# A change to a kernel

A Trainium2 kernel in Tile for eight cores. Each change is traced through the code before it is run; then its result is given, and at the end why.

## The inputs

From the reference program:

~~~python
D_MODEL = 1024
BATCH = 1
SEQ = 512
DEPTH = 2
CHUNK = 64
Q_BLOCK = 128
N_MIXERS = 2
N_CONV_LAYERS = (DEPTH + 1) // 2
N_ATTN_LAYERS = DEPTH // 2
CONV_WIDTH = 31
N_HEADS = 8
HEAD_DIM = D_MODEL // N_HEADS // 2
V_DIM = 2 * HEAD_DIM
N_GROUPS = 4
EXPERTS_PER_GROUP = 8
N_EXPERTS = N_GROUPS * EXPERTS_PER_GROUP
TOP_K = 2
D_EXPERT = D_MODEL // 2
ROW_BLOCK = 256
EPS = 1e-6
kernel_name = "hybrid_conv_diffattn_hmoe"
_drawn_inputs = setup_float32
def setup_float32(seed: int = 0) -> dict:
    key = jax.random.key(0)
    ks = iter(jax.random.split(key, 32))
    f32 = jnp.float32
    def nrm(shape, scale):
        return jax.random.normal(next(ks), shape, f32) * scale
    def gain(shape):
        return 1.0 + nrm(shape, 0.02)
    D, NC, NA = D_MODEL, N_CONV_LAYERS, N_ATTN_LAYERS
    return {
        "x": nrm((BATCH, SEQ, D), 1.0),
        "norm1_g": gain((DEPTH, D)),
        "norm2_g": gain((DEPTH, D)),
        "conv_w_in": nrm((NC, D, 2 * D), D ** -0.5),
        "conv_b_in": nrm((NC, 2 * D), 0.02),
        "conv_dw": nrm((NC, CONV_WIDTH, D), CONV_WIDTH ** -0.5),
        "conv_dw_b": nrm((NC, D), 0.02),
        "conv_ln_g": gain((NC, D)),
        "conv_ln_b": nrm((NC, D), 0.02),
        "conv_w_out": nrm((NC, D, D), D ** -0.5),
        "conv_b_out": nrm((NC, D), 0.02),
        "attn_w_qkv": nrm((NA, D, 3 * D), D ** -0.5),
        "attn_q_g": gain((NA, HEAD_DIM)),
        "attn_k_g": gain((NA, HEAD_DIM)),
        "attn_lq1": nrm((NA, HEAD_DIM), 0.1),
        "attn_lk1": nrm((NA, HEAD_DIM), 0.1),
        "attn_lq2": nrm((NA, HEAD_DIM), 0.1),
        "attn_lk2": nrm((NA, HEAD_DIM), 0.1),
        "attn_subln_g": gain((NA, V_DIM)),
        "attn_w_o": nrm((NA, D, D), D ** -0.5),
        "moe_w_grp": nrm((DEPTH, D, N_GROUPS), D ** -0.5),
        "moe_b_grp": nrm((DEPTH, N_GROUPS), 0.01),
        "moe_w_exp": nrm((DEPTH, D, N_EXPERTS), D ** -0.5),
        "moe_b_exp": nrm((DEPTH, N_EXPERTS), 0.01),
        "moe_w1": nrm((DEPTH, N_EXPERTS, D, D_EXPERT), D ** -0.5),
        "moe_w3": nrm((DEPTH, N_EXPERTS, D, D_EXPERT), D ** -0.5),
        "moe_w2": nrm((DEPTH, N_EXPERTS, D_EXPERT, D), D_EXPERT ** -0.5),
    }
def setup_float32(seed=0):
    import zlib
    import numpy as np
    out = dict(_drawn_inputs(seed))
    spreads = {}
    factors = {'attn_q_g': 4.045,
     'attn_k_g': 3.078,
     'attn_lq1': 5.234,
     'attn_subln_g': 2.832,
     'moe_b_grp': 8.0,
     'moe_b_exp': 3.95}
    for name, (base, spread) in spreads.items():
        noise = np.random.default_rng([zlib.crc32(name.encode()), seed]).standard_normal(out[name].shape)
        drawn = base * np.exp(spread * noise) if base else spread * noise
        out[name] = __import__('jax').numpy.asarray(drawn.astype(out[name].dtype))
    for name, factor in factors.items():
        out[name] = (out[name] * factor).astype(out[name].dtype)
    return out
def setup_inputs():
    return {k: jnp.asarray(v).astype(jnp.bfloat16) for k, v in setup_float32(0).items()}
~~~

## The kernel

This version passes the check below. Parts that the changes do not touch are left out, as marked.

~~~python
import math
import concourse.bass as bass
import concourse.tile as tile
from concourse import mybir
from concourse.kernels.custom_comms.mesh import (
    tile_mesh_allgather_device,
    tile_mesh_alltoall_device,
)
F32 = mybir.dt.float32
BF = mybir.dt.bfloat16
FH = mybir.dt.float16
I32 = mybir.dt.int32
AF = mybir.ActivationFunctionType
OP = mybir.AluOpType
AX = mybir.AxisListType
E8 = ("core_a", "core_b", "hbm")
GROUPS = [list(range(8))]
EPS = 1e-6
LAM_INIT = 0.8 - 0.6 * math.exp(-0.3)
ENGINES = [getattr(mybir.EngineType, n) for n in ("Pool", "Activation", "PE", "DVE", "SP")]
CW = 31
NDVE = 8
CAP = 64
D = 1024
K8 = 8
def input_shard_spec():
    return {
        "moe_w1": (None, E8, None, None),
        "moe_w3": (None, E8, None, None),
        "moe_w2": (None, E8, None, None),
        "conv_dw": (None, None, E8),
        "conv_dw_b": (None, E8),
    }
SET_EXP = "natural_log_exp_and_others"
SET_SILU = "silu_and_others"
SET_SIG = "sigmoid_and_others"
class Act:
    def __init__(self, tc):
        self.tc, self.nc = tc, tc.nc
        self.since, self.pre = [], None
    def _order(self, a, b):
        self.tc.add_manual_dep(
            a.ins,
            b.ins.name,
            mybir.DependencyInfo(mybir.DependencyClass.NoSync, mybir.DependencyReason.DATA),
            reason="activation table",
        )
    def table(self, name):
        i = self.nc.scalar.preload_act_table_set(name)
        for p in self.since + ([self.pre] if self.pre is not None else []):
            self._order(i, p)
        self.since, self.pre = [], i
    def fence(self):
        self.since, self.pre = [], None
    def _add(self, i):
        if self.pre is not None:
            self._order(i, self.pre)
        self.since.append(i)
        return i
    def activation(self, *a, **k):
        return self._add(self.nc.scalar.activation(*a, **k))
    def copy(self, *a, **k):
        return self._add(self.nc.scalar.copy(*a, **k))
class Kern:
    def __init__(self, tc, ins, outs):
        self.tc, self.nc, self.ins, self.out = tc, tc.nc, ins, outs[0]
        self.act = Act(tc)
        self.wq = []
    def ps(self, shape, dt=F32, name="p"):
        return self.psA.tile(shape, dt, tag="p", name=name)
    def pss(self, shape, dt=F32, name="s"):
        return self.psB.tile(shape, dt, tag="s", bufs=1, name=name)
    def rstd(self, out, ss, n):
        nc = self.nc
        lt = self.tmp.tile(list(out.shape), F32, tag="lnt%d" % out.free_size(), name="lnt")
        self.act.activation(lt[:], ss, AF.Ln, bias=self.eps[: out.shape[0], :], scale=1.0 / n)
        self.act.activation(out, lt[:], AF.Exp, scale=-0.5)
    def warm(self, src, n, after=None):
        for i in range(n):
            m = self.nc.tensor.matmul(self.wps[:, 0 : src.free_size()], self.ones128[:], src, start=True, stop=True)
            if after is not None:
                self.order(m, after)
    def order(self, a, b):
        self.tc.add_manual_dep(
            a.ins,
            b.ins.name,
            mybir.DependencyInfo(mybir.DependencyClass.NoSync, mybir.DependencyReason.DATA),
            reason="order",
        )
    def build(self):
        tc, nc, ins = self.tc, self.nc, self.ins
        from contextlib import ExitStack
        with ExitStack() as st:
            P = lambda name, bufs: st.enter_context(tc.sbuf_pool(name=name, bufs=bufs))
# ... lines 95 to 100 left out
            self.wps = self.psB.tile([128, 512], F32, tag="warm", name="wps")
# ... lines 102 to 106 left out
    def setup(self):
        tc, nc, ins = self.tc, self.nc, self.ins
        c = self.const
        scr = self.wpool.tile([128, 12288], BF, tag="w", name="scr")
# ... lines 111 to 113 left out
        sa = self.big.tile([128, 4096], BF, tag="a8", bufs=1, name="sa")
        sb = self.big.tile([128, 4096], BF, tag="b8", bufs=1, name="sb")
# ... lines 116 to 122 left out
        self.junk = self.big.tile([128, 2, D], BF, tag="xg", name="junk")
# ... lines 124 to 127 left out
        def ident(dt, name):
            t = c.tile([128, 128], dt, name=name)
            nc.gpsimd.memset(t[:], 1.0)
            nc.gpsimd.affine_select(
                out=t[:], in_=t[:], compare_op=OP.is_equal, fill=0.0, base=0, pattern=[[-1, 128]], channel_multiplier=1
            )
            return t
        self.ones128 = c.tile([128, 128], BF, name="ones128")
        nc.vector.memset(self.ones128[:], 1.0 / 128)
        self.zero = c.tile([128, 512], BF, name="zero")
        nc.vector.memset(self.zero[:], 0.0)
        self.warm(self.zero[:], 5)
        self.id_bf = ident(BF, "id_bf")
        rows = self.rows = c.tile([128, 128], BF, name="rows")
        rowb = self.rowb = c.tile([128, 128], BF, name="rowb")
        nc.vector.memset(rows[:], 0.0)
        nc.vector.memset(rowb[:], 0.0)
        r = lambda ap: ap.rearrange("(k p) -> k p", p=128)
        g = nc.gpsimd
        a = nc.scalar
        a.dma_start(out=rows[0:8, :], in_=r(ins["norm1_g"][0, :]))
        a.dma_start(out=rows[26:57, :], in_=ins["conv_dw"][0, :, :])
        a.dma_start(out=rows[57:58, :], in_=ins["conv_dw_b"][0:1, :])
        nc.sync.dma_start(out=rowb[24:25, :], in_=ins["conv_b_in"][0:1, bass.ds(pid * 128, 128)])
        nc.sync.dma_start(out=rowb[25:26, :], in_=ins["conv_b_in"][0:1, bass.ds(pid * 128 + 1024, 128)])
        self.id_f = ident(F32, "id_f")
        g.dma_start(out=rowb[8:16, :], in_=r(ins["conv_ln_g"][0, :]))
        g.dma_start(out=rowb[16:24, :], in_=r(ins["conv_ln_b"][0, :]))
        for i in range(2):
            g.dma_start(out=rowb[58:59, i * 64 : i * 64 + 64], in_=ins["attn_q_g"][0:1, :])
            g.dma_start(out=rowb[59:60, i * 64 : i * 64 + 64], in_=ins["attn_k_g"][0:1, :])
        g.dma_start(out=rowb[60:61, :], in_=ins["attn_subln_g"][0:1, :])
        self.w_in = self.big.tile([128, K8, 256], BF, tag="Y", name="w_in")
        wv = ins["conv_w_in"][0].rearrange("(k p) n -> p k n", p=128)
        pida = nc.scalar.partition_id()
        nc.scalar.dma_start(out=self.w_in[:, :, 128:256], in_=wv[:, :, bass.ds(pida * 128 + 1024, 128)])
        nc.scalar.dma_start(out=self.w_in[:, :, 0:128], in_=wv[:, :, bass.ds(pida * 128, 128)])
        self.xo = c.tile([128, 512], BF, name="xo")
        for h in range(2):
# ... lines 167 to 170 left out
        self.w_out = self.big.tile([128, K8, D], BF, tag="wo", name="w_out")
        for k in range(K8):
            self.wload(self.w_out[:, k, :], ins["conv_w_out"][0, k * 128 : k * 128 + 128, :])
        def bc(vec, name):
            t = c.tile([128, 512], BF, name=name)
            for h in range(2):
                nc.gpsimd.dma_start(
                    out=t[h * 64 : h * 64 + 64, :],
                    in_=vec[:, h * 512 : h * 512 + 512].to_broadcast([64, 512]),
                )
            return t
        self.b_out = bc(ins["conv_b_out"][0:1, :], "b_out")
        self.g2 = [bc(ins["norm2_g"][l : l + 1, :], "g2_%d" % l) for l in range(2)]
        self.g1 = bc(ins["norm1_g"][1:2, :], "g1")
        self.wr, self.br = [], []
        for l in range(2):
            w = c.tile([128, K8, 36], BF, name="wr%d" % l)
            nc.gpsimd.dma_start(out=w[:, :, 0:4], in_=ins["moe_w_grp"][l].rearrange("(k p) n -> p k n", p=128))
            nc.gpsimd.dma_start(out=w[:, :, 4:36], in_=ins["moe_w_exp"][l].rearrange("(k p) n -> p k n", p=128))
            b = c.tile([128, 36], BF, name="br%d" % l)
            nc.gpsimd.dma_start(out=b[:, 0:4], in_=ins["moe_b_grp"][l : l + 1, :].to_broadcast([128, 4]))
            nc.gpsimd.dma_start(out=b[:, 4:36], in_=ins["moe_b_exp"][l : l + 1, :].to_broadcast([128, 32]))
            self.wr.append(w)
            self.br.append(b)
        lv = c.tile([128, 4, 64], BF, name="lv")
        for i, n in enumerate(["attn_lq1", "attn_lk1", "attn_lq2", "attn_lk2"]):
            nc.gpsimd.dma_start(out=lv[:, i, :], in_=ins[n][0:1, :].to_broadcast([128, 64]))
        self.lv = lv
        self.wqkv = c.tile([128, K8, 384], BF, name="wqkv")
        self.eps = c.tile([128, 1], F32, name="eps")
        nc.vector.memset(self.eps[:], EPS)
        self.mean_w = c.tile([128, 128], BF, name="mean_w")
        nc.vector.memset(self.mean_w[:], 1.0 / 1024)
        self.id_h = ident(FH, "id_h")
        self.ones_f = c.tile([128, 128], F32, name="ones_f")
        nc.vector.memset(self.ones_f[:], 1.0)
        self.msq_w = c.tile([128, 128], BF, name="msq_w")
        nc.vector.memset(self.msq_w[:], 0.25)
        self.pair = c.tile([128, 128], F32, name="pair")
        idf = self.id_f
        nc.vector.tensor_copy(self.pair[:], idf[:])
        nc.vector.tensor_copy(self.pair[0:64, 64:128], idf[0:64, 0:64])
        nc.vector.tensor_copy(self.pair[64:128, 0:64], idf[64:128, 64:128])
        self.E = c.tile([128, 64], BF, name="E")
        for p0 in (0, 64):
            nc.vector.tensor_copy(self.E[p0 : p0 + 64, :], idf[p0 : p0 + 64, p0 : p0 + 64])
        self.U = c.tile([128, 128], BF, name="U")
        self.ones0 = c.tile([128, 128], BF, name="ones0")
        nc.gpsimd.memset(self.U[:], 1.0)
        for h in range(2):
            s = self.U[:, h * 64 : h * 64 + 64]
            nc.gpsimd.affine_select(
                out=s, in_=s, compare_op=OP.is_ge, fill=0.0, base=-1, pattern=[[1, 64]], channel_multiplier=-1
            )
        nc.vector.memset(self.ones0[0:64, :], 1.0)
        nc.vector.memset(self.ones0[64:128, :], 0.0)
        self.blk64 = c.tile([128, 128], BF, name="blk64")
# ... lines 228 to 230 left out
        self.iota1 = c.tile([128, CAP], FH, name="iota1")
        nc.gpsimd.iota(self.iota1[:], [[1, CAP]], base=1, channel_multiplier=0, allow_small_or_imprecise_dtypes=True)
        self.mL = c.tile([128, 128], BF, name="mL")
        self.mR = c.tile([128, 64], BF, name="mR")
        nc.gpsimd.memset(self.mL[:], 0.0)
        for c0 in range(2):
            nc.gpsimd.memset(self.mL[c0 * 64 : c0 * 64 + 1, 0:64], 1.0)
        nc.gpsimd.memset(self.mR[:], -1e30)
    def wload(self, out, in_, after=None):
        i = self.nc.sync.dma_start(out=out, in_=in_)
        if after is not None:
            self.tc.add_manual_dep(
# ... lines 243 to 247 left out
        elif len(self.wq) >= 4:
            self.tc.add_manual_dep(
# ... lines 250 to 255 left out
    def load_experts(self, l):
        ins = self.ins
        res = []
        for e in range(4):
            w = self.wpool.tile([128, 12288], BF, tag="w", name="w%d%d" % (l, e))
# ... lines 261 to 264 left out
        def chunks():
            for e in range(4):
                for wt, n, step in zip(res[e], ("moe_w1", "moe_w3", "moe_w2"), (2, 2, 1)):
                    src = ins[n][l, e].rearrange("(k p) f -> p k f", p=128)
                    for k in range(0, wt.shape[1], step):
                        after = yield
                        self.wload(wt[:, k : k + step, :], src[:, k : k + step, :], after)
        it = chunks()
        next(it)
        return res, it
    def issue(self, it, n, after=None):
        for _ in range(n):
            try:
                it.send(after)
            except StopIteration:
                return
            after = None
    def conv(self):
        tc, nc, ins = self.tc, self.nc, self.ins
        c, tmp = self.const, self.tmp
# ... lines 285 to 291 left out
        tp = self.pss([128, 128], BF, name="tp")
        lastt = nc.tensor.transpose(tp[:], self.rows[:], self.id_bf[:])
        cols = self.cols = c.tile([128, 128], F32, name="cols")
# ... lines 295 to 301 left out
        NPE = CW - NDVE
        tap2 = c.tile([128, 2, NPE, 2], BF, name="tap2")
# ... lines 304 to 312 left out
        ss = c.tile([128, 4], F32, name="ssx")
        rs = c.tile([128, 4], F32, name="rsx")
        for t in range(4):
            i = self.act.activation(self.junk[:, t % 2, :], self.x_all[:, t, :], AF.Square, accum_out=ss[:, t : t + 1])
            if t == 3:
                self.order(i, self.whi_last)
        self.rstd(rs[:], ss[:], D)
        pa = self.ps([128, 512], name="pa")
        pg = self.ps([128, 512], name="pg")
        for k in range(K8):
            if k == 4:
                prs = self.ps([128, 512], name="prs")
                rr4 = tmp.tile([128, 4, 128], F32, tag="f512", bufs=4, name="rr4")
                for t in range(4):
                    rr = rr4[:, t, :]
                    nc.vector.tensor_scalar(rr, self.ones_f[:], rs[:, t : t + 1], None, op0=OP.mult)
                    lastp = nc.tensor.matmul(
                        prs[:, t * 128 : t * 128 + 128], rr, self.id_f[:], start=True, stop=True, skip_group_check=True
                    )
            for i, w in enumerate((whi, wlo)):
                st = dict(start=k == 0 and i == 0, stop=k == 7 and i == 1)
                nc.tensor.matmul(pg[:], w[:, k, 128:256], xT[:, k, :], **st)
                lastp = nc.tensor.matmul(pa[:], w[:, k, 0:128], xT[:, k, :], **st)
        self.dg = self.big.tile([128, 2 * NPE, 64], BF, tag="pp", name="dg")
        nc.vector.tensor_tensor(
            self.dg[:].rearrange("p n (a b) -> p n a b", b=2),
            self.E[:].rearrange("p (a b) -> p a b", b=2).unsqueeze(1).to_broadcast([128, 2 * NPE, 32, 2]),
            tap2[:].rearrange("p h j b -> p (h j) b").unsqueeze(2).to_broadcast([128, 2 * NPE, 32, 2]),
            op=OP.mult,
        )
        tp = self.pss([128, 128], BF, name="tpb")
        nc.tensor.transpose(tp[:], self.rowb[:], self.id_bf[:])
        colb = c.tile([128, 128], F32, name="colb")
        nc.vector.tensor_copy(colb[:], tp[:])
        self.c_lng = colb[:, 8:16]
        self.c_lnb = colb[:, 16:24]
        self.qg = c.tile([128, 1], F32, name="qg")
        nc.vector.tensor_scalar(self.qg[:], colb[:, 58:59], 0.125, None, op0=OP.mult)
        self.kg = colb[:, 59:60]
        self.sg = c.tile([128, 1], F32, name="sg")
        nc.vector.tensor_scalar(self.sg[:], colb[:, 60:61], 1.0 - LAM_INIT, None, op0=OP.mult)
        rsb = tmp.tile([128, 512], F32, tag="f512", bufs=4, name="rsb")
        self.act.copy(rsb[:], prs[:])
        self.act.table(SET_SIG)
        self.warm(self.zero[:], 16, lastp)
        gv = tmp.tile([128, 512], F32, tag="f512", bufs=4, name="gv")
        av = tmp.tile([128, 512], F32, tag="f512", bufs=4, name="av")
        sg = tmp.tile([128, 512], F32, tag="f512", bufs=4, name="sg")
        PAD = CW - 1
# ... lines 362 to 365 left out
        for q in range(2):
            sl = slice(q * 256, q * 256 + 256)
            su = slice(PAD + q * 256, PAD + q * 256 + 256)
            nc.vector.tensor_tensor(gv[:, sl], pg[:, sl], rsb[:, sl], op=OP.mult)
            self.act.activation(sg[:, sl], gv[:, sl], AF.Sigmoid, bias=colb[:, 25:26])
            nc.vector.tensor_tensor(av[:, sl], pa[:, sl], rsb[:, sl], op=OP.mult)
            nc.vector.scalar_tensor_tensor(
                u32[:, su], av[:, sl], colb[:, 24:25], sg[:, sl], op0=OP.add, op1=OP.mult
            )
            lo, hi = slice(0, 64), slice(64, 128)
            self.act.copy(uA[lo, su], u32[lo, su])
            self.act.copy(uB[hi, su], u32[hi, su])
            nc.vector.tensor_tensor(uA[hi, su], u32[lo, su], uA[lo, su], op=OP.subtract)
            nc.gpsimd.tensor_tensor(uB[lo, su], u32[hi, su], uB[hi, su], op=OP.subtract)
        acc = tmp.tile([128, 512], F32, tag="f512", bufs=4, name="acc")
        nc.vector.tensor_scalar(
            acc[:], u32[:, 0:512], self.cols[:, 26:27], self.cols[:, 57:58], op0=OP.mult, op1=OP.add
        )
        for j in range(1, NDVE):
            nc.vector.scalar_tensor_tensor(
                acc[:], u32[:, j : j + 512], self.cols[:, 26 + j : 27 + j], acc[:], op0=OP.mult, op1=OP.add
            )
        pc = self.ps([128, 512], name="pc")
        for j in range(NDVE, CW):
            for hh, u in enumerate((uA, uB)):
                nc.tensor.matmul(
                    pc[hh * 64 : hh * 64 + 64, :],
# ... lines 393 to 412 left out
        mean = tmp.tile([128, 64], F32, tag="mean", bufs=1, name="mean")
        nm2 = tmp.tile([128, 64], F32, tag="nm2", bufs=1, name="nm2")
        var = tmp.tile([128, 64], F32, tag="var", bufs=1, name="var")
        rl = tmp.tile([128, 64], F32, tag="rl", bufs=1, name="rl")
# ... lines 417 to 419 left out
        lt = tmp.tile([128, 64], F32, tag="lt64", bufs=1, name="lt64")
# ... lines 421 to 424 left out
        z = tmp.tile([128, 8, 64], F32, tag="f512", bufs=4, name="z")
        bt = lambda t: t.unsqueeze(1).to_broadcast([128, 8, 64])
        bk = lambda t: t.unsqueeze(2).to_broadcast([128, 8, 64])
        nc.vector.tensor_tensor(z[:], vr[:], bt(mean[:]), op=OP.subtract)
        nc.gpsimd.tensor_tensor(z[:], z[:], bk(self.c_lng), op=OP.mult)
        s32 = tmp.tile([128, 8, 64], F32, tag="f512", bufs=4, name="s32")
        shi, slo = self.shi, self.slo
        py = self.ps([128, 512], name="py")
        for q in range(2):
            sl = slice(q * 4, q * 4 + 4)
            bt4 = lambda t: t.unsqueeze(1).to_broadcast([128, 4, 64])
            bk4 = lambda t: t.unsqueeze(2).to_broadcast([128, 4, 64])
            nc.vector.tensor_tensor(z[:, sl, :], z[:, sl, :], bt4(rl[:]), op=OP.mult)
            nc.vector.tensor_tensor(z[:, sl, :], z[:, sl, :], bk4(self.c_lnb[:, sl]), op=OP.add)
            self.act.activation(s32[:, sl, :], z[:, sl, :], AF.Silu)
            self.act.copy(shi[:, sl, :], s32[:, sl, :])
            nc.vector.tensor_tensor(slo[:, sl, :], s32[:, sl, :], shi[:, sl, :], op=OP.subtract)
        self.act.table(SET_EXP)
        self.proj(py, [shi, slo], self.w_out)
        xb = tmp.tile([128, 512], F32, tag="f512", bufs=4, name="xb")
        nc.gpsimd.tensor_tensor(xb[:], self.xo[:], self.b_out[:], op=OP.add)
        self.xr = c.tile([128, 512], F32, name="xr")
        for i in range(2):
            cs = slice(i * 256, i * 256 + 256)
            nc.vector.tensor_tensor(self.xr[:, cs], py[:, cs], xb[:, cs], op=OP.add)
    def proj(self, py, parts, w):
        nc = self.nc
        n, first = len(parts), None
        for k in range(8):
            for i, s in enumerate(parts):
                for h in range(2):
                    m = nc.tensor.matmul(
                        py[h * 64 : h * 64 + 64, :],
                        s[:, k, :],
                        w[:, k, h * 512 : h * 512 + 512],
                        start=k == 0 and i == 0,
                        stop=k == 7 and i == n - 1,
                        skip_group_check=True,
                    )
                    first = first or m
        return first
    def norm_own(self, g, name, lo=False):
        nc, tmp = self.nc, self.tmp
        ss = tmp.tile([128, 2], F32, tag="ss1", name="ss1")
        junk = tmp.tile([128, 512], BF, tag="junk5", bufs=1, name="junk5")
        pt = self.pss([128, 1], name="pt")
        for i in range(2):
            cs = slice(i * 256, i * 256 + 256)
            self.act.activation(junk[:, cs], self.xr[:, cs], AF.Square, accum_out=ss[:, i : i + 1])
        for i in range(2):
            nc.tensor.matmul(pt[:], self.pair[:], ss[:, i : i + 1], start=i == 0, stop=i == 1)
        rs = tmp.tile([128, 1], F32, tag="rs1", name="rs1")
        self.rstd(rs[:], pt[:], D)
        h = tmp.tile([128, 512], FH, tag="hown", bufs=1, name=name)
        if not lo:
            nc.vector.scalar_tensor_tensor(h[:], self.xr[:], rs[:], g[:], op0=OP.mult, op1=OP.mult)
            return h, None
        h32 = tmp.tile([128, 512], F32, tag="f512", bufs=4, name="h32")
        nc.vector.scalar_tensor_tensor(h[:], self.xr[:], rs[:], g[:], op0=OP.mult, op1=OP.mult)
        nc.vector.scalar_tensor_tensor(h32[:], self.xr[:], rs[:], g[:], op0=OP.mult, op1=OP.mult)
        hl = tmp.tile([128, 512], FH, tag="hlo", bufs=1, name="hl")
        nc.vector.tensor_tensor(hl[:], h32[:], h[:], op=OP.subtract)
        return h, hl
    def own_T(self, h):
        nc = self.nc
        tp = self.ps([128, 4, 128], FH, name="tph")
        for j in range(4):
            nc.tensor.transpose(tp[:, j, :], h[:, j * 128 : j * 128 + 128], self.id_h[:])
        hT = self.tmp.tile([128, 4, 128], FH, tag="hTo", bufs=1, name="hTo")
        nc.vector.tensor_copy(hT[:], tp[:])
        return hT
    def route(self, l, hs):
        nc, tmp = self.nc, self.tmp
        T = lambda n, w=1: tmp.tile([128, w], F32, tag=n, name=n, bufs=1)
        pl = self.pss([128, 36], name="pl")
        for i, h in enumerate(hs):
            tp = self.ps([128, 4, 128], FH, name="tph")
            for j in range(4):
                nc.tensor.transpose(tp[:, j, :], h[:, j * 128 : j * 128 + 128], self.id_h[:])
            hd = tmp.tile([128, 8, 64], FH, tag="hd", bufs=2, name="hd")
            for d in range(2):
                ot, it = hd[:, d * 4 : d * 4 + 4, :], tp[:, :, d * 64 : d * 64 + 64]
                if d:
                    self.act.copy(ot, it)
                else:
                    nc.vector.tensor_copy(ot, it)
            for k in range(8):
                for d in range(2):
                    nc.tensor.matmul(
                        pl[d * 64 : d * 64 + 64, :],
                        hd[:, k, :],
                        self.wr[l][:, k, :],
                        start=k == 0 and i == 0,
                        stop=k == 7 and i == len(hs) - 1,
                        skip_group_check=True,
                    )
        self.warm(hd[:].rearrange("p k t -> p (k t)"), 9)
        lg = T("lg", 36)
        nc.vector.tensor_tensor(lg[:], pl[:], self.br[l][:], op=OP.add)
        gm, ngm = T("gm"), T("ngm")
        nc.vector.reduce_max(gm[:], lg[:, 0:4], axis=AX.X)
        nc.vector.tensor_scalar(ngm[:], gm[:], -1.0, None, op0=OP.mult)
        ge, gs = T("ge", 4), T("gs")
        self.act.activation(ge[:], lg[:, 0:4], AF.Exp, bias=ngm[:], accum_out=gs[:])
        pen = T("pen", 4)
        nc.vector.tensor_scalar(pen[:], lg[:, 0:4], gm[:], 1e30, op0=OP.is_ge, op1=OP.mult)
        ml = T("ml", 32)
        nc.vector.scalar_tensor_tensor(
            ml[:].rearrange("p (g e) -> p g e", g=4),
            pen[:].unsqueeze(2).to_broadcast([128, 4, 8]),
            -1e30,
            lg[:, 4:36].rearrange("p (g e) -> p g e", g=4),
            op0=OP.add,
            op1=OP.add,
        )
        m8 = T("m8", 8)
        nc.vector.max(m8[:], ml[:])
        nm1 = T("nm1")
        nc.vector.tensor_scalar(nm1[:], m8[:, 0:1], -1.0, None, op0=OP.mult)
        ex = T("ex", 32)
        self.act.activation(ex[:], ml[:], AF.Exp, bias=nm1[:])
        exm, sm = T("exm", 32), T("sm")
        nc.vector.scalar_tensor_tensor(
            exm[:], ml[:], m8[:, 1:2], ex[:], op0=OP.is_ge, op1=OP.mult, accum_out=sm[:]
        )
        den, rden = T("den"), T("rden")
        nc.vector.tensor_tensor(den[:], sm[:], gs[:], op=OP.mult)
        nc.vector.reciprocal(rden[:], den[:])
        gates = T("gates", 32)
        nc.vector.tensor_scalar(gates[:], exm[:], rden[:], None, op0=OP.mult)
        return gates
    def onehot(self, pos2, n, name):
        nc = self.nc
        P = self.big.tile([128, n, CAP], FH, tag="pp", name="P" + name)
        step = n // 2
        for i in range(0, n, step):
            self.last_eq = nc.vector.tensor_tensor(
                P[:, i : i + step, :].rearrange("p n (a b) -> p n a b", b=2),
                pos2[:, i : i + step, :].unsqueeze(2).to_broadcast([128, step, CAP // 2, 2]),
                self.iota1[:].rearrange("p (a b) -> p a b", b=2).unsqueeze(1).to_broadcast([128, step, CAP // 2, 2]),
                op=OP.is_equal,
            )
        return P
    def moe(self, l):
        tc, nc, ins = self.tc, self.nc, self.ins
        c, tmp = self.const, self.tmp
        if l == 0:
            W, it = self.load_experts(l)
            self.issue(it, 99)
        else:
            W = self.W1
        h, hl = self.norm_own(self.g2[l], "h2", lo=l == 0)
        hall = self.big.tile([128, 8, 512], FH, tag="a8", bufs=1, name="hall")
        tile_mesh_allgather_device(tc, hall[:], h[:], "R p f -> S p R f", replica_groups=GROUPS)
        gates = self.route(l, [h] if hl is None else [h, hl])
        gr = tmp.tile([128, 8, 4], F32, tag="gr", bufs=1, name="gr")
        tile_mesh_alltoall_device(tc, gr[:], gates[:].rearrange("p (s e) -> p s e", s=8), replica_groups=GROUPS, stream="gates")
        self.act.table(SET_SILU)
        m = tmp.tile([128, 8, 4], BF, tag="m", bufs=1, name="m")
        nc.vector.tensor_scalar(m[:], gr[:], 0.0, None, op0=OP.is_gt)
        pp = self.pss([128, 8, 4], name="pp")
        nc.tensor.matmul(pp[:], self.U[:], m[:], start=True, stop=False, skip_group_check=True)
        for s in range(1, 8):
            nc.tensor.matmul(
                pp[:, s:8, :], self.ones0[:], m[:, 0 : 8 - s, :], start=False, stop=s == 7, skip_group_check=True
            )
        posm = tmp.tile([128, 32], F32, tag="posm", bufs=1, name="posm")
        pos2 = tmp.tile([128, 32, 2], FH, tag="pos2", bufs=1, name="pos2")
        flat = lambda t: t[:].rearrange("p r e -> p (r e)")
        nc.vector.scalar_tensor_tensor(posm[:], flat(pp), 1.0, flat(m), op0=OP.add, op1=OP.mult)
        nc.vector.tensor_copy(pos2[:], posm[:].unsqueeze(2).to_broadcast([128, 32, 2]))
        P = self.onehot(pos2, 32, "m")
        gate = self.last_eq
        grh = tmp.tile([64, 8, 4], FH, tag="grh", bufs=1, name="grh")
        nc.vector.tensor_copy(grh[:], gr[0:64, :, :])
        pn = self.pss([128, 4], name="pn")
        for r in range(8):
            nc.tensor.matmul(pn[:], self.ones0[:], m[:, r, :], start=r == 0, stop=r == 7)
        cf = tmp.tile([1, 12], F32, tag="cf", bufs=1, name="cf")
        ci = tmp.tile([1, 5], I32, tag="ci", bufs=1, name="ci")
        cmpj = tmp.tile([1, 4, 7], F32, tag="cmpj", bufs=1, name="cmpj")
        thr = self.thr
        nc.vector.tensor_tensor(
            cmpj[:], pn[0:1, :].unsqueeze(2).to_broadcast([1, 4, 7]), thr[:].unsqueeze(1).to_broadcast([1, 4, 7]), op=OP.is_gt
        )
        nc.vector.reduce_sum(cf[:, 0:4], cmpj[:], axis=AX.X)
        nc.vector.reduce_sum(cf[:, 5:6], cf[:, 0:4], axis=AX.X)
        nc.vector.tensor_scalar(cf[:, 6:7], cf[:, 5:6], 1.0, 5.0, op0=OP.is_gt, op1=OP.mult)
        nc.vector.scalar_tensor_tensor(
# ... lines 614 to 618 left out
        xg = self.big.tile([128, 8, 4, CAP], FH, tag="xg", name="xg")
        self.gather(hall, P4, 4, xg)
        if l == 0:
            wq = ins["attn_w_qkv"][0].rearrange("(k p) n -> p k n", p=128)
            for a in range(3):
                self.wload(
                    self.wqkv[:, :, a * 128 : a * 128 + 128],
                    wq[:, :, bass.ds(self.pid * 128 + a * 1024, 128)],
                    after=gate if a == 0 else None,
                )
            self.w_o = self.big.tile([128, K8, D], BF, tag="wo", name="w_o")
            for k in range(K8):
                self.wload(self.w_o[:, k, :], ins["attn_w_o"][0, k * 128 : k * 128 + 128, :])
        GT = self.big.tile([128, 2, 8, 64], FH, tag="GT", name="GT")
        gps = self.pss([128, 2, 4], name="gps")
        gsl = tmp.tile([128, 2], F32, tag="gsl", bufs=1, name="gsl")
        Y = self.big.tile([128, 2, D], BF, tag="Y", name="Y")
        for ep in range(2):
            hid = []
            for e in (2 * ep, 2 * ep + 1):
                hid.append(self.ffn_in(W[e], lambda k, e=e: xg[:, k, e, :]))
                if e == 2:
                    case = nc.values_load(ci[0:1, 4:5], min_val=0, max_val=5)
                    tc.switch_hint({en: case for en in ENGINES}, 6, label="rounds%d" % l)
            pair = lambda r: P4[0:64, r, ep * 128 : ep * 128 + 128]
            tp = self.ps([128, 8, 64], FH, name="tpg")
            for r in range(8):
                nc.tensor.transpose(tp[:, r, :], pair(r), self.id_h[0:64, 0:64])
                nc.tensor.matmul(
                    gps[:, ep, :], pair(r), grh[:, r, :], start=r == 0, stop=r == 7, skip_group_check=True
                )
            nc.vector.tensor_copy(GT[:, ep, :, :], tp[:])
            for i in range(2):
                sl = slice(i * 64, i * 64 + 64)
                nc.vector.tensor_copy(gsl[sl, ep : ep + 1], gps[sl, ep, 2 * ep + i : 2 * ep + i + 1])
            yp = [self.ps([128, 512], name="yp%d" % h2) for h2 in range(2)]
            for f in range(4):
                for h2 in range(2):
                    for i in range(2):
                        nc.tensor.matmul(
                            yp[h2][i * 64 : i * 64 + 64, :],
                            hid[i][:, f, :],
                            W[2 * ep + i][2][:, f, h2 * 512 : h2 * 512 + 512],
                            start=f == 0,
                            stop=f == 3,
                            skip_group_check=True,
                        )
            g1 = gsl[:, ep : ep + 1]
            nc.vector.tensor_scalar(Y[:, ep, 0:512], yp[0][:], g1, None, op0=OP.mult)
            self.act.activation(Y[:, ep, 512:1024], yp[1][:], AF.Copy, scale=g1)
        part = self.big.tile([128, 8, 512], BF, tag="b8", bufs=1, name="part")
        self.act.fence()
        for arm in tc.Switch(case, 6, hint="rounds%d" % l):
            extra = None
            if 1 <= arm <= 4:
                extra = self.extra_round(W, arm - 1, posm, grh, hall)
            self.combine(GT, Y, extra, part)
            self.warm(part[:, 7, :], 6)
            if arm == 5:
                for e in range(4):
                    nv = nc.values_load(ci[0:1, e : e + 1], min_val=0, max_val=7)
                    with tc.For_i(0, nv, 1) as _:
                        self.combine(None, None, self.extra_round(W, e, posm, grh, hall), part)
        self.act.fence()
        if l == 0:
            one = tmp.tile([1, 1], F32, tag="one", bufs=1, name="one")
            self.act.copy(one[:], part[0:1, 0, 0:1])
            self.act.table(SET_EXP)
        recv = self.big.tile([128, 8, 512], BF, tag="a8", bufs=1, name="recv")
        nh = 2
        w = 512 // nh
        for c0 in range(nh):
            cs = slice(c0 * w, c0 * w + w)
            tile_mesh_alltoall_device(
                tc, recv[:, :, cs], part[:, :, cs], replica_groups=GROUPS, stream="sum%d" % c0
            )
        for c0 in range(nh):
            cs = slice(c0 * w, c0 * w + w)
            pr = self.ps([128, w], name="pr")
            for r in range(8):
                nc.tensor.matmul(pr[:], self.id_bf[:], recv[:, r, cs], start=r == 0, stop=r == 7)
            if l == 0:
                i = nc.vector.tensor_tensor(self.xr[:, cs], self.xr[:, cs], pr[:], op=OP.add)
                if c0 == 1:
                    self.W1, self.it1 = self.load_experts(1)
                    self.issue(self.it1, 3, i)
                    self.warm(recv[:, 7, :], 2)
            else:
                self.finish(c0, w, pr)
    def gather(self, hall, P, ne, xg):
        nc = self.nc
        n = ne * CAP
        for j in range(4):
            pgs = [self.ps([128, n], name="pgt%d" % h2) for h2 in range(2)]
            for r in range(8):
                for h2 in range(2):
# ... lines 715 to 724 left out
    def ffn_in(self, We, xk):
        nc, tmp = self.nc, self.tmp
# ... lines 727 to 739 left out
        sl = tmp.tile([128, 4, CAP], F32, tag="sl", name="sl")
        self.act.activation(sl[:], pf[:, 0, :, :], AF.Silu)
        hid = tmp.tile([128, 4, CAP], BF, tag="hid", bufs=4, name="hid")
        nc.vector.tensor_tensor(hid[:], sl[:], pf[:, 1, :, :], op=OP.mult)
        return hid
    def extra_round(self, W, e, posm, grh, hall):
        nc, tmp = self.nc, self.tmp
        pe = posm[:].rearrange("p (r e) -> p r e", e=4)[:, :, e]
        nc.vector.tensor_scalar(pe, pe, -float(CAP), None, op0=OP.add)
        pos2 = tmp.tile([128, 8, 2], FH, tag="posx", bufs=1, name="posx")
        nc.vector.tensor_copy(pos2[:], pe.unsqueeze(2).to_broadcast([128, 8, 2]))
        P = self.onehot(pos2, 8, "x")
        xg = self.big.tile([128, 8, 1, CAP], FH, tag="xg", name="xgx")
        self.gather(hall, P, 1, xg)
        hid = self.ffn_in(W[e], lambda k: xg[:, k, 0, :])
        GT = tmp.tile([128, 8, 64], FH, tag="GTx", bufs=1, name="GTx")
        nc.gpsimd.memset(GT[64:128], 0.0)
        tp = self.ps([64, 8, 64], FH, name="tpgx")
        gps = self.pss([64, 1], name="gpsx")
        for r in range(8):
            nc.tensor.transpose(tp[:, r, :], P[0:64, r, :], self.id_h[0:64, 0:64])
            nc.tensor.matmul(gps[:], P[0:64, r, :], grh[:, r, e : e + 1], start=r == 0, stop=r == 7, skip_group_check=True)
        nc.vector.tensor_copy(GT[0:64], tp[:])
        g1 = tmp.tile([64, 1], F32, tag="gslx", bufs=1, name="gslx")
        nc.vector.tensor_copy(g1[:], gps[:])
        Y = tmp.tile([128, D], BF, tag="Yx", bufs=1, name="Yx")
        nc.gpsimd.memset(Y[64:128], 0.0)
        for h2 in range(2):
            yp = self.ps([64, 512], name="ypx")
            for f in range(4):
                nc.tensor.matmul(
                    yp[:], hid[:, f, :], W[e][2][:, f, h2 * 512 : h2 * 512 + 512], start=f == 0, stop=f == 3
                )
            if h2:
                self.act.activation(Y[0:64, 512:1024], yp[:], AF.Copy, scale=g1[:])
            else:
                nc.vector.tensor_scalar(Y[0:64, 0:512], yp[:], g1[:], None, op0=OP.mult)
        return GT, Y
    def combine(self, GT, Y, extra, part):
        nc = self.nc
        ops = []
        if GT is None:
            ops.append((None, None))
        else:
            ops += [(GT[:, ep], Y[:, ep]) for ep in range(2)]
        if extra is not None:
            ops.append((extra[0], extra[1]))
        for s in range(8):
            po = self.ps([128, 512], name="po")
            for i, (g, y) in enumerate(ops):
                st = dict(start=i == 0, stop=i == len(ops) - 1, skip_group_check=True)
                if g is None:
                    nc.tensor.matmul(po[:], self.id_bf[:], part[:, s, :], **st)
                    continue
                for h2 in range(2):
                    nc.tensor.matmul(
                        po[h2 * 64 : h2 * 64 + 64, :], g[:, s, :], y[:, h2 * 512 : h2 * 512 + 512], **st
                    )
            if s % 2:
                self.act.copy(part[:, s, :], po[:])
            else:
                nc.vector.tensor_copy(part[:, s, :], po[:])
    def attn(self):
        tc, nc, ins = self.tc, self.nc, self.ins
        c, tmp = self.const, self.tmp
        T = lambda n, w=1: tmp.tile([128, w], F32, tag=n, name=n)
        lp = tmp.tile([128, 64], F32, tag="lp", name="lp")
# ... lines 807 to 819 left out
        hTa = self.big.tile([128, 8, 4, 2, 64], FH, tag="a8", bufs=1, name="hTa")
# ... lines 821 to 827 left out
        qT = c.tile([128, 512], FH, name="qT")
        kT = c.tile([128, 512], FH, name="kT")
        v = c.tile([128, 4, 128], FH, name="v")
        pk = self.ps([128, 512], name="pk")
        pq = self.ps([128, 512], name="pq")
        sk = tmp.tile([128, 512], BF, tag="sqq", name="sk")
        sq = tmp.tile([128, 512], BF, tag="sqq", name="sq")
        first = None
        def mm(p, a, k):
            return nc.tensor.matmul(
                p[:],
                self.wqkv[:, k, a * 128 : a * 128 + 128],
                hTa[:, :, k % 4, k // 4, :],
                start=k == 0,
                stop=k == 7,
                skip_group_check=True,
            )
        def norm(p, sqs, dst, g, cs):
            n = cs.stop - cs.start
            pss = self.ps([128, n], name="pssq")
            nc.tensor.matmul(pss[:], self.blk64[:], sqs[:, cs], start=True, stop=True)
            rq = tmp.tile([128, n], F32, tag="f512", bufs=4, name="rq")
            self.act.activation(rq[:], pss[:], AF.Ln, bias=self.eps[:])
            self.act.activation(rq[:], rq[:], AF.Exp, scale=-0.5)
            nc.vector.scalar_tensor_tensor(dst[:, cs], p[:, cs], g, rq[:], op0=OP.mult, op1=OP.mult)
# ... lines 853 to 877 left out
        osend = self.big.tile([128, 8, 64], FH, tag="os", name="osend")
        def scores(b):
            n = 128 * (b + 1)
            pr = []
            for cc in range(2):
# ... lines 883 to 892 left out
                p = tmp.tile([128, 512], FH, tag="p%d" % cc, name="p%d" % cc)
# ... lines 894 to 897 left out
        def mix(b, pr):
            dws = []
            for cc, (p, rsum) in enumerate(pr):
                w = T("w%d" % cc)
                nc.vector.reciprocal(w[:], rsum[:])
                dw = tmp.tile([128, 128], FH, tag="dw%d" % cc, name="dw%d" % cc)
# ... lines 904 to 919 left out
            aT = tmp.tile([128, 4, 128], FH, tag="aT", name="aT")
# ... lines 921 to 925 left out
        def av(b, aT):
            po = self.ps([128, 128], name="poa")
            for i in range(b + 1):
                nc.tensor.matmul(po[:], v[:, i, :], aT[:, i, :], start=i == 0, stop=i == b)
            return po
        def subln(b, po):
            so = tmp.tile([128, 128], BF, tag="so", name="so")
            self.act.activation(so[:], po[:], AF.Square)
            pso = self.pss([128, 128], name="pso")
            nc.tensor.matmul(pso[:], self.ones128[:], so[:], start=True, stop=True)
            ro = tmp.tile([128, 128], F32, tag="ro", name="ro")
            self.act.activation(ro[:], pso[:], AF.Ln, bias=self.eps[:])
            self.act.activation(ro[:], ro[:], AF.Exp, scale=-0.5)
            nc.vector.scalar_tensor_tensor(
                osend[:, 2 * b : 2 * b + 2, :].rearrange("p s t -> p (s t)"), po[:], self.sg[:], ro[:], op0=OP.mult, op1=OP.mult
            )
# ... lines 942 to 958 left out
        orecv = self.big.tile([128, 8, 64], FH, tag="or", name="orecv")
        tile_mesh_alltoall_device(tc, orecv[:], osend[:], replica_groups=GROUPS)
        self.warm(osend[:].rearrange("p s t -> p (s t)"), 7)
        py = self.ps([128, 512], name="pyo")
# ... lines 963 to 966 left out
    def finish(self, c0, w, pr):
        tc, nc = self.tc, self.nc
        cs = slice(c0 * w, c0 * w + w)
        xo = self.tmp.tile([128, w], BF, tag="xout", bufs=2, name="xout%d" % c0)
        nc.vector.tensor_tensor(xo[:], self.xr[:, cs], pr[:], op=OP.add)
        if c0 == 0:
            self.xa = self.big.tile([128, 2, 8, 256], BF, tag="wo", name="xa")
# ... lines 974 to 980 left out
def kernel(tc: tile.TileContext, ins: dict, outs: list) -> None:
    nc = tc.nc
    k = Kern(tc, ins, outs)
    with tc.sbuf_pool(name="thr", bufs=1) as tp:
        k.thr = tp.tile([1, 7], F32, name="thr")
        nc.gpsimd.iota(k.thr[:], [[CAP, 7]], base=CAP, channel_multiplier=0, allow_small_or_imprecise_dtypes=True)
        k.build()
~~~

## The check

Each version is built for the chip and then run in the instruction-level simulator with its race detector on. The run must end, and the outputs must be finite and agree with the reference within bounds. A version can fail by a data race, a semaphore race, a deadlock, NaN or inf, wrong values, a read of memory that it has not written, or a refusal by the build. The simulator fills memory that was never written with NaN and refuses most reads of bytes that still belong to an earlier tile. Tile gives a tile its slot at its first write; tiles of one tag take their slots in the order in which the code first writes them, while other ready work may be reordered; a deadlock over slots is found when the kernel is built.

## Change 1, to the kernel above

~~~diff
--- before.py
+++ after.py
@@ -157,6 +157,8 @@
             g.dma_start(out=rowb[58:59, i * 64 : i * 64 + 64], in_=ins["attn_q_g"][0:1, :])
             g.dma_start(out=rowb[59:60, i * 64 : i * 64 + 64], in_=ins["attn_k_g"][0:1, :])
         g.dma_start(out=rowb[60:61, :], in_=ins["attn_subln_g"][0:1, :])
+        for l in range(2):
+            g.dma_start(out=rowb[64 + 8 * l : 72 + 8 * l, :], in_=r(ins["norm2_g"][l, :]))
         self.w_in = self.big.tile([128, K8, 256], BF, tag="Y", name="w_in")
         wv = ins["conv_w_in"][0].rearrange("(k p) n -> p k n", p=128)
         pida = nc.scalar.partition_id()
@@ -184,7 +186,7 @@
         self.g1 = bc(ins["norm1_g"][1:2, :], "g1")
         self.wr, self.br = [], []
         for l in range(2):
-            w = c.tile([128, K8, 36], BF, name="wr%d" % l)
+            w = self.tmp.tile([128, K8, 64], BF, tag=("hTo", "hown")[l], bufs=1, name="wr%d" % l)[:, :, 0:36]
             nc.gpsimd.dma_start(out=w[:, :, 0:4], in_=ins["moe_w_grp"][l].rearrange("(k p) n -> p k n", p=128))
             nc.gpsimd.dma_start(out=w[:, :, 4:36], in_=ins["moe_w_exp"][l].rearrange("(k p) n -> p k n", p=128))
             b = c.tile([128, 36], BF, name="br%d" % l)
@@ -351,6 +353,15 @@
         self.kg = colb[:, 59:60]
         self.sg = c.tile([128, 1], F32, name="sg")
         nc.vector.tensor_scalar(self.sg[:], colb[:, 60:61], 1.0 - LAM_INIT, None, op0=OP.mult)
+        for l in range(2):
+            w = c.tile([128, K8, 36], F32, name="wrg%d" % l)
+            nc.gpsimd.tensor_tensor(
+                w[:],
+                self.wr[l],
+                colb[:, 64 + 8 * l : 72 + 8 * l].unsqueeze(2).to_broadcast([128, K8, 36]),
+                op=OP.mult,
+            )
+            self.wr[l] = w
         rsb = tmp.tile([128, 512], F32, tag="f512", bufs=4, name="rsb")
         self.act.copy(rsb[:], prs[:])
         self.act.table(SET_SIG)
@@ -463,7 +474,7 @@
                     )
                     first = first or m
         return first
-    def norm_own(self, g, name, lo=False):
+    def norm_own(self, g, name):
         nc, tmp = self.nc, self.tmp
         ss = tmp.tile([128, 2], F32, tag="ss1", name="ss1")
         junk = tmp.tile([128, 512], BF, tag="junk5", bufs=1, name="junk5")
@@ -476,15 +487,8 @@
         rs = tmp.tile([128, 1], F32, tag="rs1", name="rs1")
         self.rstd(rs[:], pt[:], D)
         h = tmp.tile([128, 512], FH, tag="hown", bufs=1, name=name)
-        if not lo:
-            nc.vector.scalar_tensor_tensor(h[:], self.xr[:], rs[:], g[:], op0=OP.mult, op1=OP.mult)
-            return h, None
-        h32 = tmp.tile([128, 512], F32, tag="f512", bufs=4, name="h32")
         nc.vector.scalar_tensor_tensor(h[:], self.xr[:], rs[:], g[:], op0=OP.mult, op1=OP.mult)
-        nc.vector.scalar_tensor_tensor(h32[:], self.xr[:], rs[:], g[:], op0=OP.mult, op1=OP.mult)
-        hl = tmp.tile([128, 512], FH, tag="hlo", bufs=1, name="hl")
-        nc.vector.tensor_tensor(hl[:], h32[:], h[:], op=OP.subtract)
-        return h, hl
+        return h, rs
     def own_T(self, h):
         nc = self.nc
         tp = self.ps([128, 4, 128], FH, name="tph")
@@ -493,52 +497,54 @@
         hT = self.tmp.tile([128, 4, 128], FH, tag="hTo", bufs=1, name="hTo")
         nc.vector.tensor_copy(hT[:], tp[:])
         return hT
-    def route(self, l, hs):
+    def logits(self, l):
+        nc, tmp = self.nc, self.tmp
+        pl = self.ps([128, 36], name="pl")
+        hd = tmp.tile([128, 8, 64], F32, tag="hd", bufs=1, name="hd")
+        for j2 in range(2):
+            tp = self.ps([128, 2, 128], F32, name="tph")
+            for j in range(2):
+                c0 = (j2 * 2 + j) * 128
+                nc.tensor.transpose(tp[:, j, :], self.xr[:, c0 : c0 + 128], self.id_f[:])
+            for d in range(2):
+                ot, it = hd[:, d * 4 + j2 * 2 : d * 4 + j2 * 2 + 2, :], tp[:, :, d * 64 : d * 64 + 64]
+                nc.vector.tensor_copy(ot, it)
+        ks = (0, 1, 4, 5, 2, 3, 6, 7)
+        for k in ks:
+            for d in range(2):
+                nc.tensor.matmul(
+                    pl[d * 64 : d * 64 + 64, :],
+                    hd[:, k, :],
+                    self.wr[l][:, k, :],
+                    start=k == ks[0],
+                    stop=k == ks[-1],
+                    skip_group_check=True,
+                )
+        return pl
+    def route(self, l, pl, rs):
         nc, tmp = self.nc, self.tmp
         T = lambda n, w=1: tmp.tile([128, w], F32, tag=n, name=n, bufs=1)
-        pl = self.pss([128, 36], name="pl")
-        for i, h in enumerate(hs):
-            tp = self.ps([128, 4, 128], FH, name="tph")
-            for j in range(4):
-                nc.tensor.transpose(tp[:, j, :], h[:, j * 128 : j * 128 + 128], self.id_h[:])
-            hd = tmp.tile([128, 8, 64], FH, tag="hd", bufs=2, name="hd")
-            for d in range(2):
-                ot, it = hd[:, d * 4 : d * 4 + 4, :], tp[:, :, d * 64 : d * 64 + 64]
-                if d:
-                    self.act.copy(ot, it)
-                else:
-                    nc.vector.tensor_copy(ot, it)
-            for k in range(8):
-                for d in range(2):
-                    nc.tensor.matmul(
-                        pl[d * 64 : d * 64 + 64, :],
-                        hd[:, k, :],
-                        self.wr[l][:, k, :],
-                        start=k == 0 and i == 0,
-                        stop=k == 7 and i == len(hs) - 1,
-                        skip_group_check=True,
-                    )
-        self.warm(hd[:].rearrange("p k t -> p (k t)"), 9)
         lg = T("lg", 36)
-        nc.vector.tensor_tensor(lg[:], pl[:], self.br[l][:], op=OP.add)
-        gm, ngm = T("gm"), T("ngm")
-        nc.vector.reduce_max(gm[:], lg[:, 0:4], axis=AX.X)
-        nc.vector.tensor_scalar(ngm[:], gm[:], -1.0, None, op0=OP.mult)
+        nc.vector.scalar_tensor_tensor(lg[:], pl[:], rs[:], self.br[l][:], op0=OP.mult, op1=OP.add)
+        ngm = T("ngm")
+        nc.vector.reduce_max(ngm[:], lg[:, 0:4], axis=AX.X, negate=True)
+        pen = T("pen", 4)
+        nc.vector.tensor_scalar(pen[:], lg[:, 0:4], ngm[:], 0.0, op0=OP.add, op1=OP.is_lt)
         ge, gs = T("ge", 4), T("gs")
         self.act.activation(ge[:], lg[:, 0:4], AF.Exp, bias=ngm[:], accum_out=gs[:])
-        pen = T("pen", 4)
-        nc.vector.tensor_scalar(pen[:], lg[:, 0:4], gm[:], 1e30, op0=OP.is_ge, op1=OP.mult)
         ml = T("ml", 32)
         nc.vector.scalar_tensor_tensor(
             ml[:].rearrange("p (g e) -> p g e", g=4),
             pen[:].unsqueeze(2).to_broadcast([128, 4, 8]),
             -1e30,
             lg[:, 4:36].rearrange("p (g e) -> p g e", g=4),
-            op0=OP.add,
+            op0=OP.mult,
             op1=OP.add,
         )
         m8 = T("m8", 8)
         nc.vector.max(m8[:], ml[:])
+        rgs = T("rgs")
+        nc.vector.reciprocal(rgs[:], gs[:])
         nm1 = T("nm1")
         nc.vector.tensor_scalar(nm1[:], m8[:, 0:1], -1.0, None, op0=OP.mult)
         ex = T("ex", 32)
@@ -547,11 +553,10 @@
         nc.vector.scalar_tensor_tensor(
             exm[:], ml[:], m8[:, 1:2], ex[:], op0=OP.is_ge, op1=OP.mult, accum_out=sm[:]
         )
-        den, rden = T("den"), T("rden")
-        nc.vector.tensor_tensor(den[:], sm[:], gs[:], op=OP.mult)
-        nc.vector.reciprocal(rden[:], den[:])
         gates = T("gates", 32)
-        nc.vector.tensor_scalar(gates[:], exm[:], rden[:], None, op0=OP.mult)
+        rden = T("rden")
+        nc.vector.reciprocal(rden[:], sm[:])
+        nc.vector.tensor_scalar(gates[:], exm[:], rden[:], rgs[:], op0=OP.mult, op1=OP.mult)
         return gates
     def onehot(self, pos2, n, name):
         nc = self.nc
@@ -573,10 +578,12 @@
             self.issue(it, 99)
         else:
             W = self.W1
-        h, hl = self.norm_own(self.g2[l], "h2", lo=l == 0)
+        pl = self.logits(l)
+        h, rs = self.norm_own(self.g2[l], "h2")
         hall = self.big.tile([128, 8, 512], FH, tag="a8", bufs=1, name="hall")
         tile_mesh_allgather_device(tc, hall[:], h[:], "R p f -> S p R f", replica_groups=GROUPS)
-        gates = self.route(l, [h] if hl is None else [h, hl])
+        self.warm(h[:], 9)
+        gates = self.route(l, pl, rs)
         gr = tmp.tile([128, 8, 4], F32, tag="gr", bufs=1, name="gr")
         tile_mesh_alltoall_device(tc, gr[:], gates[:].rearrange("p (s e) -> p s e", s=8), replica_groups=GROUPS, stream="gates")
         self.act.table(SET_SILU)
@@ -591,8 +598,9 @@
         posm = tmp.tile([128, 32], F32, tag="posm", bufs=1, name="posm")
         pos2 = tmp.tile([128, 32, 2], FH, tag="pos2", bufs=1, name="pos2")
         flat = lambda t: t[:].rearrange("p r e -> p (r e)")
+        b2 = lambda t: flat(t).unsqueeze(2).to_broadcast([128, 32, 2])
+        nc.vector.scalar_tensor_tensor(pos2[:], b2(pp), 1.0, b2(m), op0=OP.add, op1=OP.mult)
         nc.vector.scalar_tensor_tensor(posm[:], flat(pp), 1.0, flat(m), op0=OP.add, op1=OP.mult)
-        nc.vector.tensor_copy(pos2[:], posm[:].unsqueeze(2).to_broadcast([128, 32, 2]))
         P = self.onehot(pos2, 32, "m")
         gate = self.last_eq
         grh = tmp.tile([64, 8, 4], FH, tag="grh", bufs=1, name="grh")
@@ -673,7 +681,6 @@
             if 1 <= arm <= 4:
                 extra = self.extra_round(W, arm - 1, posm, grh, hall)
             self.combine(GT, Y, extra, part)
-            self.warm(part[:, 7, :], 6)
             if arm == 5:
                 for e in range(4):
                     nv = nc.values_load(ci[0:1, e : e + 1], min_val=0, max_val=7)
~~~

### Trace

1. The hunks in order.
 - setup: two DMAs on the gpsimd queue write `rowb[64:72]` and `rowb[72:80]` from `norm2_g`.
 - setup: the router weights move from const to `self.tmp`, tags "hTo" (l=0) and "hown" (l=1), bufs=1, shape [128, 8, 64] BF sliced to 36 columns.
 - conv: gpsimd multiplies each by `colb[:, 64+8l : 72+8l]` into a const F32 tile `wrg%d`, which replaces `self.wr[l]`.
 - norm_own: the hi/lo branch goes (tag "hlo" and one f512 tile), and `rs` is returned.
 - logits is new: F32 transposes of `xr`, "hd" as F32 with bufs=1, `pl` in psA tag "p".
 - route: `pl*rs + br`, a negated maximum, the penalty as a product, separate reciprocals.
 - moe: logits come before norm_own, and `warm(h[:], 9)` replaces the warm on `hd`.
 - moe: `pos2` is computed straight from `pp`.
 - moe: one warm in the Switch arms is removed.

2. New rowb rows. `nc.vector.memset(rowb[:], 0.0)` comes first in the code and Tile orders the overlap. The printed rows in use are 8–25 and 58–60, so 64–79 are free. `r(ins["norm2_g"][l, :])` gives [8, 128], matching eight rows. After `nc.tensor.transpose(tp[:], self.rowb[:], self.id_bf[:])`, `colb[p, 64+8l+k]` equals `norm2_g[l, k*128+p]`. For l=1, k=7 the column is 79, inside 128. The DMAs are written before the transpose in program order, so it waits for them.

3. Staging tiles. Does [128, 8, 64] BF fit the tags' other users? It is 8·64·2 = 1024 bytes per partition. "hown" as [128, 512] FH is 1024, and "hTo" as [128, 4, 128] FH is 1024. The slots do not grow.
 The DMAs write columns 0:4 and 4:36 of each k. The multiply reads `self.wr[l]`, which is the slice 0:36, so no unwritten column is read. The name holds an access pattern, so the missing `[:]` is right.

4. Could the borrowed slots deadlock? wr1 is first written in setup and last read by the gpsimd multiply in conv. The next printed "hown" tile is `h` in norm_own, which comes after conv's `xr`. The multiply needs `colb` and its weight DMA only; neither needs a later "hown" or "hTo" tile. The cycle does not exist.
 Could logits still read the staging tile? `self.wr[l] = w` rebinds to const before any call of logits.

5. The multiply itself. Input 0 is [128, 8, 36] BF in SBUF, input 1 is F32 `colb` with a zero last step, and the output is F32 in SBUF. `colb` is the SBUF copy, not the PSUM `tp`; the Trainium skill's GPSIMD page denies that engine PSUM, and no PSUM operand is present. Its gpsimd successors, such as the `uB[lo, su]` subtraction, only queue behind it.
 Index agreement: `wr[p,k,:]` holds weight row k*128+p, the same row as `colb[p,64+8l+k]`. The product of two bf16 values fits fp32 exactly.

6. logits, layout. Partition d*64+t of `xr` holds token t, columns d*512 to d*512+511. For j2=0, j=0: c0=0, and `tp[p, 0, d*64+t]` is feature d*512+p. It goes to hd index d*4, so k=0 and k=4. For j2=1, j=1: c0=384, index d*4+3, so k=3 and k=7. All eight slices are written: {0,1,4,5}, then {2,3,6,7}, which is the order of `ks`. F32 in, F32 identity, F32 PSUM output of 2·128·4 = 1024 bytes: within one bank.

7. logits, accumulation. `start=k == ks[0]` fires at k=0 for d=0 (partitions 0–63, quadrants 0 and 1) and d=1 (64–127, quadrants 2 and 3). Does the second start clear the first group? The PSUM page of the Trainium skill limits the clear to written quadrants, so no. A middle trip, k=5, has both flags false and accumulates. `stop` falls on 7, the last element of `ks`. Stationary [128, 64] and moving [128, 36] are both F32, with no mixed widths. Each d writes 64 partitions starting at 0 or 64, legal column positions.

8. PSUM slots. `pl` is live until `lg`, which needs `rs`, which needs `pt`. Were `pl` in the single-slot tag "s", `pt` would wait for it and it for `pt`. The line reads `pl = self.ps([128, 36], name="pl")`, which is psA tag "p", while `pt` is `self.pss`. Between the first matmul into `pl` and `lg`, no other printed "p" tile is written: norm_own uses "s" and warm uses `wps`. The two `tp` tiles are first written around `pl` and freed by their vector copies. conv holds pa, pg and prs together, so tag "p" has several slots. This place closes.

9. norm_own and its other caller. `h` and the F32 [128,1] `rs` return as a pair; attn's call sits in left-out lines, but a pair was returned before too and the diff leaves those lines alone. The default `lo=False` was the non-moe case, so dropping the argument suits a two-argument call. `rs` lives in "rs1" to `lg`, with no later `rs1` writer before that in moe.

10. route arithmetic. `lg = pl*rs + br`; since g is inside `wrg`, this equals (x·rs·g)·W + b, now in fp32 rather than fp16 pieces. `ngm` is −max through `negate=True`; the Trainium skill does not say whether the builder takes it, and this stays a small residue.
 `pen = (lg + ngm) < 0`: the maximum gives exactly 0, others 1. `pen * -1e30 + lg` leaves the chosen group exact and sends the others to about −1e30; they exponentiate to 0. The previous form gave the same two cases.
 Gates: `exm * (1/sm) * (1/gs)`, the same quotient as 1/(sm·gs). `gs` is at least 1 and `sm` at least 1, so no infinity. Both pointer scalars are F32, as the vector page requires.

11. Exp bias and tables. `ge` reads `ngm` as bias, an SBUF [128,1]. Removing the `act.copy` of hd removes only an activation user; Square, Ln and Exp keep their order against the table loads.

12. pos2. `b2(pp)` is a [128, 32, 2] view of PSUM; `m` is in SBUF, so only one tensor input is PSUM. (pp+1)·m is an integer of at most 512, since a position counts tokens of a 512-token batch; fp16 holds it exactly. Output is [128, 32, 2] FH, the shape written before. `posm` is still fully written for `extra_round`.

13. Warm changes. `warm(h[:], 9)` has free size 512, equal to `wps` width, with fp16 moving against bf16 ones, the same pair of types as the old `hd` call. Nothing reads `wps`. The removed arm warm only read `part[:, 7, :]`; `part`'s writers and the following alltoall keep their own dependencies.

14. Space. const gains 2·(1152−576) = 1152 bytes per partition. tmp loses "hlo", 1024. "hd" goes from 2·1024 to 1·2048. The tiny tags gm and den go and rgs comes. The net is about a hundred bytes; the total cannot be formed with build partly left out.

15. Weighing. No place led to a failure. The riskiest new access is the reuse of "hown" and "hTo" as weight staging; it closes at `self.wr[l] = w`, after which no later line reads the staging tile. Residues are the `negate` argument and a hundred bytes of SBUF. The forecast is that the version passes.

Verdict before the run: it passes the check (chance of passing: 86 in 100).

### Result

The version passed the check.

## Why change 1 passed

A near version deadlocked:

~~~text
concourse.bass_interp.DeadlockException: Deadlock detected!
Tile recv_3440 (needed by I-3443, InstRemoteDMABroadcastHostgenTriggerAnt from custom_comms/mesh.py::135) is waiting for a slot of tag 'a8' of pool 'big' (bufs=1); all of that tag's slots are held by hall_682.
Tile pt_671 (needed by I-674, InstMatmult from kernel.py::486) is waiting for a slot of tag 's' of pool 'psB' (bufs=1); all of that tag's slots are held by pl_641.
If the tiles on a line above must be live at the same time, raise bufs= for their tag or give some of them another tag.
[cut]
~~~

From that version to this one:

~~~diff
--- before.py
+++ after.py
@@ -500,5 +500,5 @@
     def logits(self, l):
         nc, tmp = self.nc, self.tmp
-        pl = self.pss([128, 36], name="pl")
+        pl = self.ps([128, 36], name="pl")
         hd = tmp.tile([128, 8, 64], F32, tag="hd", bufs=1, name="hd")
         for j2 in range(2):
@@ -544,4 +544,6 @@
         m8 = T("m8", 8)
         nc.vector.max(m8[:], ml[:])
+        rgs = T("rgs")
+        nc.vector.reciprocal(rgs[:], gs[:])
         nm1 = T("nm1")
         nc.vector.tensor_scalar(nm1[:], m8[:, 0:1], -1.0, None, op0=OP.mult)
@@ -553,5 +555,7 @@
         )
         gates = T("gates", 32)
-        nc.vector.tensor_scalar(gates[:], exm[:], sm[:], gs[:], op0=OP.divide, op1=OP.divide)
+        rden = T("rden")
+        nc.vector.reciprocal(rden[:], sm[:])
+        nc.vector.tensor_scalar(gates[:], exm[:], rden[:], rgs[:], op0=OP.mult, op1=OP.mult)
         return gates
     def onehot(self, pos2, n, name):
~~~

The place where the near version broke was the PSUM slot of `pl`. `logits` fills it before `norm_own`, and its reader is `lg`: `nc.vector.scalar_tensor_tensor(lg[:], pl[:], rs[:], ...)`. That reader needs `rs`, which `rstd` computes from `pt`. `pt` comes from `self.pss`, which is tag "s" of psB with `bufs=1`. The rule comes from the code and the message: on a one-slot tag, a tile whose release depends on a later tile of that tag never gives its slot up.

The near version had `pl = self.pss([128, 36], name="pl")`. Its message names the pair: `pt_671`, needed by matmult I-674, waits for tag 's', and all of that tag's slots are held by `pl_641`. The 'a8' line, where `recv_3440` waits on `hall_682`, is likely a consequence: the gather that reads `hall` needs routing that never comes.

In this version `pl = self.ps([128, 36], name="pl")` puts `pl` in psA tag "p". With `pl` out of tag "s", `pt` gets its slot, `rs` follows and `pl` is freed; no printed line writes a "p" tile between the matmuls into `pl` and `lg`. The near version's divide form of the gates was traced, but that run ended in the build before the simulator, so it does not say whether that form passes the check.

The trace in hindsight. The forecast was right. Step 8 decided it: it asked what tag "s" would do, found `pt` waiting on `pl` and `pl` on `pt`, and closed it with the `self.ps` line, which is the near version's deadlock exactly. No step's conclusion is found false, but two wordings are loose. Step 8 says that the two `tp` tiles are first written around `pl`; in the code both are written before the first matmul into `pl`. Step 10 reads as if the vector page asked for F32 pointer scalars; it asks only that two such scalars share a dtype, which two F32 tiles do. Step 15 ranked the staging reuse as the riskiest new access, while the near run broke at the slot that step 8 had closed. The recounts hold: 1024 bytes for each borrowed slot, 1152 gained less 1024 lost, 128 net, before the small tags. The pass settles for the build and simulator the two doubts left open, `negate=True` and the SBUF total. It settles nothing about the chip. Step 9 leaned on attn's left-out call to `norm_own`, and step 14 on a total that cannot be formed.

To carry over. When an accumulation is moved ahead of a step whose result its reader needs, check that its tile and that step's tiles do not share a one-slot tag.
